# A change to a kernel

A Trainium2 kernel in Tile for eight cores. Each change is traced through the code before it is run; then its result is given, and at the end why.

## The inputs

From the reference program:

~~~python
D_MODEL = 1024
BATCH = 1
SEQ = 512
DEPTH = 2
CHUNK = 64
HEAD_DIM = 64
QBLOCK = 128
ROPE_THETA = 10000.0
EPS = 1e-6
NEG = -1e30
A_HEADS = 8
IDX_HEADS = 4
IDX_DIM = 64
IDX_TOPK_MAX = 256
B_HEADS = 8
B_PAST_CHUNKS = 8
B_REL_CLIP = 256
C_HEADS = 8
D_HEADS = 8
D_KV_HEADS = 2
D_GROUP = D_HEADS // D_KV_HEADS
D_WINDOW = 128
D_WINDOW_CHUNKS = -(-D_WINDOW // CHUNK)
D_FF = 2816
CONV_WIDTH = 3
N_EVEN = (DEPTH + 1) // 2
N_ODD = DEPTH // 2
EVEN_SPLITS = (A_HEADS * HEAD_DIM, A_HEADS * HEAD_DIM, A_HEADS * HEAD_DIM,
               IDX_HEADS * IDX_DIM, IDX_DIM, IDX_HEADS,
               B_HEADS * HEAD_DIM, B_HEADS * HEAD_DIM, B_HEADS * HEAD_DIM)
ODD_SPLITS = (C_HEADS * HEAD_DIM, C_HEADS * HEAD_DIM, C_HEADS * HEAD_DIM, C_HEADS,
              D_HEADS * HEAD_DIM, D_KV_HEADS * HEAD_DIM, D_KV_HEADS * HEAD_DIM)
EVEN_IN = sum(EVEN_SPLITS)
ODD_IN = sum(ODD_SPLITS)
EVEN_OUT = (A_HEADS + B_HEADS) * HEAD_DIM
_drawn_inputs = setup_float32
def setup_float32(seed: int = 0) -> dict:
    key = jax.random.key(0)
    ks = jax.random.split(key, 17)
    f32 = jnp.float32
    nrm = lambda k, shape, s: jax.random.normal(k, shape, f32) * s
    return {
        'x': nrm(ks[0], (BATCH, SEQ, D_MODEL), 1.0),
        'norm_mix_g': 1.0 + nrm(ks[1], (DEPTH, D_MODEL), 0.1),
        'norm_ffn_g': 1.0 + nrm(ks[2], (DEPTH, D_MODEL), 0.1),
        'norm_out_g': 1.0 + nrm(ks[3], (D_MODEL,), 0.1),
        'even_w_in': nrm(ks[4], (N_EVEN, D_MODEL, EVEN_IN), D_MODEL ** -0.5),
        'even_w_out': nrm(ks[5], (N_EVEN, EVEN_OUT, D_MODEL), EVEN_OUT ** -0.5),
        'idx_k_ln_g': 1.0 + nrm(ks[6], (N_EVEN, IDX_DIM), 0.1),
        'idx_k_ln_b': nrm(ks[7], (N_EVEN, IDX_DIM), 0.02),
        'rel_bias': nrm(ks[8], (N_EVEN, B_HEADS, 2 * B_REL_CLIP + 1), 0.5),
        'odd_w_in': nrm(ks[9], (N_ODD, D_MODEL, ODD_IN), D_MODEL ** -0.5),
        'odd_w_out': nrm(ks[10], (N_ODD, ODD_OUT, D_MODEL), ODD_OUT ** -0.5),
        'forget_b': jax.random.uniform(ks[11], (N_ODD, C_HEADS), f32, 1.0, 5.0),
        'sinks': nrm(ks[12], (N_ODD, D_HEADS), 1.0),
        'ffn_w_up': nrm(ks[13], (DEPTH, D_MODEL, 2 * D_FF), D_MODEL ** -0.5),
        'ffn_conv_w': nrm(ks[14], (DEPTH, CONV_WIDTH, 2 * D_FF), CONV_WIDTH ** -0.5),
        'ffn_conv_b': nrm(ks[15], (DEPTH, 2 * D_FF), 0.02),
        'ffn_w_down': nrm(ks[16], (DEPTH, D_FF, D_MODEL), D_FF ** -0.5),
    }
def setup_float32(seed=0):
    import zlib
    import numpy as np
    out = dict(_drawn_inputs(seed))
    spreads = {}
    factors = {'idx_k_ln_b': 4.264, 'sinks': 8.0}
    for name, (base, spread) in spreads.items():
        noise = np.random.default_rng([zlib.crc32(name.encode()), seed]).standard_normal(out[name].shape)
        drawn = base * np.exp(spread * noise) if base else spread * noise
        out[name] = jnp.asarray(drawn.astype(out[name].dtype))
    for name, factor in factors.items():
        out[name] = (out[name] * factor).astype(out[name].dtype)
    return out
def setup_inputs():
    return {k: jnp.asarray(v).astype(jnp.bfloat16) for k, v in setup_float32(0).items()}
~~~

## The kernel

This version passes the check below. Parts that the changes do not touch are left out, as marked.

~~~python
import numpy as np
import ml_dtypes
from concourse import mybir, bass
BF = mybir.dt.bfloat16
F32 = mybir.dt.float32
AF = mybir.ActivationFunctionType
ALU = mybir.AluOpType
AX = mybir.AxisListType
RG = [list(range(8))]
NEG = -1e30
EPS = 1e-6
FP = 118
STAG = 5
WAIT0 = 6
WAIT1 = 2
MASKWAIT = 1
PE_G = True
PE_U = True
def input_shard_spec():
    c = ("core_a", "core_b", "hbm")
    return {
        "norm_ffn_g": (None, c),
        "even_w_out": (None, None, c),
        "odd_w_out": (None, None, c),
        "ffn_w_down": (None, None, c),
        "forget_b": (None, c),
        "sinks": (None, c),
        "rel_bias": (None, c, None),
    }
def _tables():
    inv = 1.0 / (10000.0 ** (np.arange(0, 64, 2, dtype=np.float32) / 64))
    ang = np.arange(512, dtype=np.float32)[:, None] * inv[None, :]
    c, s = np.cos(ang), np.sin(ang)
    return np.concatenate([c, c, -s, s], axis=1).astype(np.float32)
def kernel(tc, ins, outs):
    nc = tc.nc
# ... lines 37 to 42 left out
    p = np.arange(128)
    ident_np = np.eye(128, dtype=np.float32)
    tri_np = (p[:, None] <= p[None, :]).astype(np.float32)
    causal_np = np.where(p[None, :] <= p[:, None], 0.0, NEG).astype(np.float32)
# ... lines 47 to 56 left out
    with (
        tc.sbuf_pool(name="wt", bufs=1) as wt,
        tc.sbuf_pool(name="gx", bufs=1) as gx,
        tc.sbuf_pool(name="wk", bufs=2) as wk,
        tc.sbuf_pool(name="sm", bufs=4) as sm,
        tc.psum_pool(name="psum", bufs=8) as psp,
        tc.tile_pool(name="dr", bufs=1, space=bass.MemoryType.DRAM) as dr,
    ):
        maskG = gx.tile([128, 3, 512], BF, name="maskG")
        yG = [gx.tile([128, 8, 128], BF, name=f"yG{b}") for b in range(4)]
        Gx = [[gx.tile([128, 8, 65], F32, name=f"G{b}{i}") for i in range(2)] for b in range(4)]
        aG = [gx.tile([128, 8, 3, 128], BF, name=f"aG{b}") for b in range(4)]
        allg = [maskG[:]] + [t[:] for t in yG] + [t[:] for g in Gx for t in g] + [t[0:FP] for t in aG]
        with tc.collective(replica_groups=RG, shared_outs=allg, sems=33) as cc:
            body(locals())
def body(v):
    tc, nc, ins, out, pid, cc = (v[k] for k in ("tc", "nc", "ins", "out", "pid", "cc"))
    wt, wk, sm, psp, dr = (v[k] for k in ("wt", "wk", "sm", "psp", "dr"))
    maskG, yG, Gx, aG = (v[k] for k in ("maskG", "yG", "Gx", "aG"))
    rope_d, adm_d, cbf_d, tri_d, ropeb_d = (v[k] for k in ("rope_d", "adm_d", "cbf_d", "tri_d", "ropeb_d"))
    dma = nc.sync.dma_start
    nsem = [0]
    def gather(dst, src, pattern, **sizes):
        s = cc.sems[nsem[0]]
        nsem[0] += 1
        inc = cc.remote_dma_broadcast_einops(dst, src, remote_sem=s, repeat=pattern, sizes=sizes or None)
        cc.wait_inc(s, inc, acquire=[dst])
    ixc = tc.sbuf_pool(name="ix", bufs=1)
    ix = ixc.__enter__()
    xpc = tc.sbuf_pool(name="xp", bufs=1)
    xp = xpc.__enter__()
    xt = xp.tile([128, 4, 1024], BF, name="xt")
    cbf = wt.tile([128, 896], BF, name="cbf")
    gv = wt.tile([12, 128], BF, name="gv")
# ... lines 91 to 99 left out
    rdram = dr.tile([1, 768], BF, name="rdram")
    adma(out=rdram[0:1, 0:513], in_=ins["rel_bias"][0])
    adma(out=rdram[0:1, 513:768].rearrange("o (i u) -> o i u", u=1), in_=bass.AP(ins["rel_bias"], 512, [[513, 1], [0, 255], [1, 1]]))
    wi0 = ix.tile([128, 8, 324], BF, name="wi0")
    dma(out=wi0[:], in_=ins["even_w_in"][0][:, 1536:1860].rearrange("(a p) d -> p a d", p=128))
    lnr = ix.tile([128, 2, 64], BF, name="lnr")
# ... lines 106 to 108 left out
    tC = ix.tile(B4, F32, name="tC")
    tD = ix.tile(B4, F32, name="tD")
    rope = ix.tile([128, 4, 128], F32, name="rope")
    dma(out=rope[:], in_=rope_d[:, :].rearrange("(b p) d -> p b d", p=128))
    ropeq = ix.tile([48, 128], F32, name="ropeq")
    adm = ix.tile([128, 256], BF, name="adm")
    nc.gpsimd.memset(adm[:], 0.0)
    gvo = wt.tile([4, 128], BF, name="gvo")
    dma(out=gvo[0:1, :], in_=ins["norm_mix_g"][1:2, bass.ds(pid * 128, 128)])
# ... lines 118 to 122 left out
    win = [wt.tile([128, 8, 384], BF, name="win0"), wt.tile([128, 8, 385], BF, name="win1")]
    def load_cols(dst, src, off):
        n = dst.shape[-1]
        dma(out=dst, in_=src[:, bass.ds(off, n)].rearrange("(a p) d -> p a d", p=128))
    ropeb = wt.tile([128, 4, 128], BF, name="ropeb")
    dma(out=ropeb[:], in_=ropeb_d[:, :].rearrange("(b p) d -> p b d", p=128))
    dma(out=cbf[:, 128:896], in_=cbf_d[:, 128:896])
    cv = wt.tile([16, 354], BF, name="cv")
# ... lines 131 to 136 left out
    xo = wt.tile([128, 4, 128], BF, name="xo")
    dma(out=xo[:], in_=ins["x"][0][:, bass.ds(pid * 128, 128)].rearrange("(b p) d -> p b d", p=128))
    toep = wt.tile([128, 512], BF, name="toep")
    dma(out=toep[:], in_=bass.AP(rdram[:].tensor, rdram[:].offset + 129, [[1, 128], [1, 512]]))
    wup, wdn = [None, None], [None, None]
    def load_out(name, t):
        src = ins[name][0]
        dma(out=t[0:64], in_=src[0:512, :].rearrange("(a p) d -> p a d", p=64))
        dma(out=t[64:128], in_=src[512:1024, :].rearrange("(a p) d -> p a d", p=64))
    def load_up(l, pool):
        wup[l] = pool.tile([128, 8, 2, 354], BF, name=f"wup{l}")
        nc.gpsimd.memset(wup[l][:, :, :, 352:354], 0.0)
        for g in range(2):
            dma(out=wup[l][:, :, g, 0:352], in_=ins["ffn_w_up"][l][:, bass.ds(pid * 352 + 2816 * g, 352)].rearrange("(a p) d -> p a d", p=128))
    def load_dn(l, pool):
        wdn[l] = pool.tile([128, 8, 3, 128], BF, name=f"wdn{l}")
        src = ins["ffn_w_down"][l].rearrange("(r f) d -> r f d", r=8)
        for r in range(8):
            dma(out=wdn[l][0:117, r], in_=src[r, 0:351, :].rearrange("(p m) d -> p m d", m=3))
        dma(out=wdn[l][117:118, :, 0, :], in_=src[:, 351:352, :].rearrange("r o d -> o r d"))
    wout = [wt.tile([128, 8, 128], BF, name=f"wout{l}") for l in range(2)]
# ... lines 158 to 165 left out
    fb = wt.tile([128, 1], BF, name="fb")
    dma(out=fb[:], in_=bass.AP(ins["forget_b"], 0, [[0, 128], [1, 1]]))
    sk = wt.tile([1, 1], BF, name="sk")
    dma(out=sk[:], in_=ins["sinks"][:, :])
    tri = wt.tile([128, 128], F32, name="tri")
# ... lines 171 to 174 left out
    onesb = wt.tile([128, 128], BF, name="onesb")
    nc.vector.memset(onesb[:], 1.0)
    mhalf = wt.tile([128, 4], F32, name="mhalf")
    nc.vector.memset(mhalf[:], -0.5)
    onesf = wt.tile([128, 128], F32, name="onesf")
    nc.vector.memset(onesf[:], 1.0)
    tpx = psp.tile([128, 1024], BF, name="tp", tag="ps")
    nc.tensor.transpose(tpx[:, 0:8], gv[0:8, :], cbf[0:8, 0:8])
    gcol = wt.tile([128, 8], F32, name="gcol")
    nc.vector.tensor_scalar(out=gcol[:], in0=tpx[:, 0:8], scalar1=32.0, scalar2=None, op0=ALU.mult)
    G0 = wt.tile([128, 4, 8, 128], BF, name="G0")
    ss0 = wt.tile([128, 4], F32, name="ss0")
    rs0 = wt.tile([128, 4], F32, name="rs0")
    hqa = wt.tile([128, 8, 48], BF, name="hqa")
    for b in range(4):
        tp = psp.tile([128, 1024], BF, name="tp", tag="ps")
# ... lines 191 to 199 left out
    for b in range(4):
        junk = wk.tile([128, 1024], BF, name="ob")
# ... lines 202 to 212 left out
    def rope_ops(eng, dst, x, tab, shape, name, dt):
        A = (xq if dt == F32 else wk).tile([128] + shape, dt, name=name + "A")[:x.shape[0]]
        B = (xq if dt == F32 else wk).tile([128] + shape, dt, name=name + "B")[:x.shape[0]]
        bc = lambda t, n: t.unsqueeze(1).to_broadcast([x.shape[0], shape[0], n])
        eng.tensor_tensor(out=A, in0=x, in1=bc(tab[:, 0:64], 64), op=ALU.mult)
        eng.tensor_tensor(out=B[:, :, 0:32], in0=x[:, :, 32:64], in1=bc(tab[:, 64:96], 32), op=ALU.mult)
        eng.tensor_tensor(out=B[:, :, 32:64], in0=x[:, :, 0:32], in1=bc(tab[:, 96:128], 32), op=ALU.mult)
        eng.tensor_tensor(out=dst, in0=A, in1=B, op=ALU.add)
    def emit_index():
        pki = psp.tile([128, 512], F32, name="pm", tag="ps")
# ... lines 223 to 225 left out
        pq = psp.tile([128, 512], F32, name="pm", tag="ps")
        for a in range(8):
            nc.tensor.matmul(pq[0:48, 0:324], lhsT=hqa[:, a, :], rhs=wi0[:, a, :], start=(a == 0), stop=(a == 7))
        tpc = psp.tile([128, 1024], BF, name="tp", tag="ps")
# ... lines 230 to 232 left out
        ksum = sm.tile([128, 4], F32, name="ksum")
        nc.vector.tensor_reduce(out=ksum[:], in_=pk3, axis=AX.X, op=ALU.add)
        kc = ix.tile(B4, F32, name="kc")
        nc.vector.scalar_tensor_tensor(out=kc[:], in0=ksum[:].unsqueeze(2).to_broadcast(B4), scalar=-1.0 / 64, in1=pk3, op0=ALU.mult, op1=ALU.add)
        ksq = ix.tile(B4, F32, name="ksq")
        kg = ix.tile(B4, F32, name="kg")
# ... lines 239 to 241 left out
        kB = ix.tile(B4, F32, name="kB")
        pool.tensor_tensor(out=kB[:, :, lo], in0=kg[:, :, hi], in1=rope[:, :, 64:96], op=ALU.mult)
        pool.tensor_tensor(out=kB[:, :, hi], in0=kg[:, :, lo], in1=rope[:, :, 96:128], op=ALU.mult)
        kA = ix.tile(B4, F32, name="kA")
        nc.vector.tensor_tensor(out=kA[:], in0=kg[:], in1=rope[:, :, 0:64], op=ALU.mult)
        nc.vector.tensor_scalar(out=ss0[:], in0=ss0[:], scalar1=1024 * EPS, scalar2=None, op0=ALU.add)
        ve = sm.tile([128, 4], F32, name="ve")
        kvar = sm.tile([128, 4], F32, name="kvar")
        nc.vector.tensor_reduce(out=kvar[:], in_=ksq[:], axis=AX.X, op=ALU.add)
        nc.vector.tensor_scalar(out=ve[:], in0=ss0[:], scalar1=EPS, scalar2=None, op0=ALU.mult)
        qib = xq.tile([48, 4, 64], BF, name="qib")
        rqA = xq.tile([48, 4, 64], F32, name="rqA")
        rqB = xq.tile([48, 4, 64], F32, name="rqB")
# ... lines 255 to 257 left out
        krs = sm.tile([128, 4], F32, name="krs")
# ... lines 259 to 265 left out
        wq = sm.tile([128, 4], F32, name="wq")
        pool.memset(wq[:], 0.0)
        kib = xq.tile(B4, BF, name="kib")
# ... lines 269 to 272 left out
        tpq = psp.tile([128, 1024], BF, name="tp", tag="ps")
        for i in range(4):
            nc.tensor.transpose(tpq[0:64, 48 * i:48 * i + 48], qib[:, i], cbf[0:48, 0:48])
        tpk = psp.tile([128, 1024], BF, name="tp", tag="ps")
        for b in range(4):
            nc.tensor.transpose(tpk[0:64, 128 * b:128 * b + 128], kib[:, b], ident)
        kiT = xq.tile([64, 512], BF, name="kiT")
        qiT = xq.tile([64, 4, 64], BF, name="qiT")
# ... lines 281 to 284 left out
        sc = xq.tile([128, 256], F32, name="score")
        for h in range(4):
            ps = psp.tile([128, 512], F32, name="pss", tag="ps")
            for u in range(2):
                nc.tensor.matmul(ps[64 * u:64 * u + 64, 0:256], lhsT=qiT[:, h, :], rhs=kiT[:, 256 * u:256 * u + 256], start=True, stop=True)
            rl = xq.tile([128, 256], F32, name="rl", bufs=2)
# ... lines 291 to 293 left out
    def topk(sc, kA):
        scw = xq.tile([128, 256], F32, name="scw")
        tv = xq.tile([128, 128], F32, name="tv")
        for it in range(16):
            src = sc if it == 0 else scw
            t8 = tv[:, 8 * it:8 * it + 8]
            nc.vector.max(out=t8, in_=src[:])
            yield
            if it < 15:
                nc.vector.match_replace(out=scw[:], in_to_replace=t8, in_values=src[:], imm_value=-3e38)
                yield
        hi_v = tv[64:128, :]
        rev = bass.AP(hi_v.tensor, hi_v.offset + 127, [list(hi_v.ap[0]), [-1, 128]])
        mm = xq.tile([64, 128], F32, name="mm")
        nc.vector.tensor_tensor(out=mm[:], in0=tv[0:64, :], in1=rev, op=ALU.max)
        yield
        thr = sm.tile([128, 1], F32, name="thr")
        nc.vector.tensor_reduce(out=thr[0:64], in_=mm[:], axis=AX.X, op=ALU.min)
        yield
        nc.vector.tensor_copy(out=thr[64:128], in_=thr[0:64])
        yield
        gt = kA[:].rearrange("p b d -> p (b d)")
        eq = xq.tile([128, 256], F32, name="eq")
        cg = sm.tile([128, 1], F32, name="cg")
        ce = sm.tile([128, 1], F32, name="ce")
        nc.vector.tensor_scalar(out=gt, in0=sc[:], scalar1=thr[:], scalar2=0.0, op0=ALU.is_gt, op1=ALU.add, accum_out=cg[:])
        nc.vector.tensor_scalar(out=eq[:], in0=sc[:], scalar1=thr[:], scalar2=0.0, op0=ALU.is_equal, op1=ALU.add, accum_out=ce[:])
        off = sm.tile([128, 1], F32, name="off")
        nc.vector.tensor_tensor(out=off[0:64], in0=cg[0:64], in1=cg[64:128], op=ALU.add)
        nc.vector.tensor_scalar(out=gt, in0=gt, scalar1=-NEG, scalar2=NEG, op0=ALU.mult, op1=ALU.add)
        nc.vector.tensor_tensor(out=off[64:128], in0=off[0:64], in1=ce[0:64], op=ALU.add)
        yield
        nc.vector.tensor_tensor_scan(out=scw[:], data0=eq[:], data1=eq[:], initial=off[:], op0=ALU.add, op1=ALU.bypass)
        yield
        nc.vector.scalar_tensor_tensor(out=eq[:], in0=scw[:], scalar=128.0, in1=eq[:], op0=ALU.is_le, op1=ALU.mult)
        yield
        mk = wt.tile([128, 256], BF, name="mk")
        nc.vector.scalar_tensor_tensor(out=mk[:], in0=eq[:], scalar=-NEG, in1=gt, op0=ALU.mult, op1=ALU.add)
        s_ = cc.sems[nsem[0]]
        nsem[0] += 1
        inc = 0
        for h in range(2):
            inc += cc.remote_dma_broadcast_einops(maskG[:, :, 256 * h:256 * h + 256], mk[64 * h:64 * h + 48, :], remote_sem=s_, repeat="R (b j) k -> S (R j) b k", sizes=dict(b=3))
        cc.wait_inc(s_, inc, acquire=[maskG[:]])
    def emit_hres():
        tpx = psp.tile([128, 1024], BF, name="tp", tag="ps")
        for b in range(4):
            nc.tensor.transpose(tpx[:, 128 * b:128 * b + 128], xo[:, b, :], ident)
        nc.tensor.transpose(tpx[:, 512:515], gvo[0:3, :], cbf[0:3, 0:3])
        nc.scalar.copy(out=hres[:], in_=tpx[:, 0:512])
        nc.scalar.activation(out=gown[:], in_=tpx[:, 512:515], func=AF.Copy, scale=32.0)
    hres = wt.tile([128, 512], F32, name="hres")
    gown = wt.tile([128, 3], F32, name="gown")
    cvT = wt.tile([128, 3, 16], F32, name="cvT")
    GS = [g for g, on in ((0, PE_G), (1, PE_U)) if on]
    diag = [wt.tile([128, max(len(GS), 1), 3, 4, FP], BF, name=f"diag{l}") for l in range(2)]
    def build_diag(l, eng):
        for gi, g in enumerate(GS):
            for m in range(3):
                for t in range(4):
                    r = (l * 3 + t) * 2 + g if t < 3 else 12 + 2 * l + g
                    eng.tensor_scalar(out=diag[l][0:FP, gi, m, t, :], in0=ident[0:FP, 0:FP], scalar1=cvT[0:FP, m, r:r + 1], scalar2=1.0, op0=ALU.mult, op1=ALU.mult)
                    yield
    qT = [wt.tile([128, 512], BF, name=f"qT{l}") for l in range(2)]
    kT = [wt.tile([128, 512], BF, name=f"kT{l}") for l in range(2)]
    qkv = [wt.tile([128, 4, 384], BF, name=f"qkv{l}") for l in range(2)]
    hs = [wt.tile([128, 6, 514], BF, name=f"hs{l}") for l in range(2)]
    for l in range(2):
        nc.gpsimd.memset(hs[l][:, :, 0:2], 0.0)
    nlf = wt.tile([128, 4], F32, name="nlf")
    nlfs = wt.tile([128, 4], F32, name="nlfs")
    negF = wt.tile([33, 512], BF, name="negF")
    nc.gpsimd.memset(negF[:], 0.0)
    def mm_in(l, b, G):
        ps = psp.tile([128, 512], F32, name="pm", tag="ps")
        N = 384 + l
        for a in range(8):
            nc.tensor.matmul(ps[:, 0:N], lhsT=G[:, a, 0:128], rhs=win[l][:, a, 0:N], start=(a == 0), stop=(a == 7))
        return ps
    def in_proj(l, b, G, rs):
        ps = mm_in(l, b, G)
        yield
        yield from pace(5)
        if l == 1:
            z = sm.tile([128, 1], F32, name="z")
            nc.vector.scalar_tensor_tensor(out=z[:], in0=ps[:, 384:385], scalar=rs, in1=fb[:], op0=ALU.mult, op1=ALU.add)
        nc.scalar.activation(out=qkv[l][:, b, :], in_=ps[:, 0:384], func=AF.Copy, scale=rs)
        yield
        if l == 1:
            mz = sm.tile([128, 1], F32, name="mz")
            nc.vector.tensor_scalar(out=mz[:], in0=z[:], scalar1=0.0, scalar2=None, op0=ALU.min)
            az = sm.tile([128, 1], F32, name="az")
            nc.scalar.activation(out=az[:], in_=z[:], func=AF.Abs)
            u = sm.tile([128, 1], F32, name="u")
            nc.scalar.activation(out=u[:], in_=az[:], func=AF.Exp, scale=-1.0)
            ln = sm.tile([128, 1], F32, name="ln")
            nc.scalar.activation(out=ln[:], in_=u[:], func=AF.Ln, bias=1.0)
        x = qkv[l][:, b, 0:256].rearrange("p (s h d) -> p s h d", s=2, h=2)[:, :, l, :]
        rope_ops(nc.vector if l else nc.gpsimd, x, x, ropeb[:, b, :], [2, 64], "rp", BF)
        yield
        if l == 0:
            yield from pace(2)
        tp = psp.tile([128, 1024], BF, name="tp", tag="ps")
        nc.tensor.transpose(tp[:, 0:128], qkv[l][:, b, 0:128], ident)
        nc.tensor.transpose(tp[:, 128:256], qkv[l][:, b, 128:256], ident)
        yield
        if l == 0:
            nc.scalar.activation(out=qT[l][:, 128 * b:128 * b + 128], in_=tp[:, 0:128], func=AF.Copy, scale=0.125)
        else:
            nc.vector.tensor_scalar(out=qT[l][:, 128 * b:128 * b + 128], in0=tp[:, 0:128], scalar1=0.125, scalar2=None, op0=ALU.mult)
        nc.scalar.copy(out=kT[l][:, 128 * b:128 * b + 128], in_=tp[:, 128:256])
        if l == 1:
            nc.vector.tensor_tensor(out=nlf[:, b:b + 1], in0=ln[:], in1=mz[:], op=ALU.subtract)
            yield
            pf = psp.tile([128, 512], F32, name="pa", tag="ps")
            if b:
                nc.tensor.matmul(pf[0:1, 0:128], lhsT=nlfs[:, b - 1:b], rhs=onesf[:], start=True, stop=False)
            nc.tensor.matmul(pf[0:1, 0:128], lhsT=nlf[:, b:b + 1], rhs=tri[:], start=(b == 0), stop=True)
            if b == 0:
                nc.vector.tensor_copy(out=nlfs[:, 0:1], in_=nlf[:, 0:1])
            else:
                nc.vector.tensor_tensor(out=nlfs[:, b:b + 1], in0=nlfs[:, b - 1:b], in1=nlf[:, b:b + 1], op=ALU.add)
            yield
            cols = slice(128 * b, 128 * b + 128)
            nc.vector.tensor_copy(out=negF[0:1, cols], in_=pf[0:1, 0:128])
            nc.vector.tensor_tensor(out=negF[32:33, cols], in0=pf[0:1, 0:128], in1=negF[0:1, cols], op=ALU.subtract)
        yield
    def scores(l, b, hd):
        s = psp.tile([128, 512], F32, name="pss", tag="ps")
        p0 = 64 * hd
        n = 128 * (b + 1)
        nx, k0 = n, 0
        qs = qT[l][p0:p0 + 64, 128 * b:128 * b + 128]
        if l == 0 and hd == 0:
            msk = chunkm if b == 0 else maskG[:, b - 1, 0:n]
            nc.tensor.matmul(s[:, 0:n], lhsT=qs, rhs=kT[l][p0:p0 + 64, 0:n], start=True, stop=False)
            nc.tensor.matmul(s[:, 0:n], lhsT=ident, rhs=msk, start=False, stop=True)
        elif l == 0:
            nc.tensor.matmul(s[:, 0:n], lhsT=qs, rhs=kT[l][p0:p0 + 64, 0:n], start=True, stop=False)
            for c in range(b + 1):
                d = b - c
                nc.tensor.matmul(s[:, 128 * c:128 * c + 128], lhsT=toep[:, 128 * d:128 * d + 128], rhs=anti, start=False, stop=(c == b))
        elif hd == 0:
            nc.tensor.matmul(s[:, 0:n], lhsT=qs, rhs=kT[l][p0:p0 + 64, 0:n], start=True, stop=False)
            nc.tensor.matmul(s[:, n - 128:n], lhsT=ident, rhs=causal, start=False, stop=False)
            nc.tensor.matmul(s[:, 0:n], lhsT=onesb[0:33, :], rhs=negF[:, 0:n], start=False, stop=True)
        else:
            k0 = max(b - 1, 0)
            n = 128 * (b + 1 - k0)
            nx = n + 1
            nc.tensor.matmul(s[:, 0:n], lhsT=ident, rhs=winm[:, 256 - n:256], start=True, stop=False)
            nc.tensor.matmul(s[:, 0:n], lhsT=qs, rhs=kT[l][p0:p0 + 64, 128 * k0:128 * k0 + n], start=False, stop=False)
            nc.tensor.matmul(s[:, n:n + 1], lhsT=onesb[0:1, :], rhs=sk[:], start=False, stop=True)
        return s, n, nx, k0
    def attend(l, b, heads, y, act_scale=False):
        sc = []
        for hd in heads:
            sc.append(scores(l, b, hd))
            yield
        Ps = []
        rsum = sm.tile([128, 2], F32, name="rsum", bufs=8)
        for i, (s, n, nx, k0) in enumerate(sc):
            mx = sm.tile([128, 1], F32, name="mx")
            nc.vector.tensor_reduce(out=mx[:], in_=s[:, 0:nx], axis=AX.X, op=ALU.max, negate=True)
            P = wk.tile([128, 520], BF, name="P", bufs=3)
            nc.scalar.activation(out=P[:, 0:nx], in_=s[:, 0:nx], func=AF.Exp, bias=mx[:], accum_out=rsum[:, i:i + 1])
            Ps.append(P)
            yield
        yield
        tp = psp.tile([128, 1024], BF, name="tp", tag="ps")
        PT = wk.tile([128, 1024], BF, name="PT", bufs=3)
        c0 = 0
        for i, (s, n, nx, k0) in enumerate(sc):
            for k in range(n // 128):
                nc.tensor.transpose(tp[:, c0 + 128 * k:c0 + 128 * k + 128], Ps[i][:, 128 * k:128 * k + 128], ident)
            c0 += n
        yield
        nc.scalar.copy(out=PT[:, 0:c0], in_=tp[:, 0:c0])
        ri = sm.tile([128, 2], F32, name="ri")
        nc.vector.reciprocal(out=ri[:, 0:len(heads)], in_=rsum[:, 0:len(heads)])
        yield
        o = psp.tile([128, 512], F32, name="pa", tag="ps")
        c0 = 0
        for i, (s, n, nx, k0) in enumerate(sc):
            hd, nb = heads[i], n // 128
            for k in range(nb):
                nc.tensor.matmul(o[:, 64 * i:64 * i + 64], lhsT=PT[:, c0 + 128 * k:c0 + 128 * k + 128], rhs=qkv[l][:, k0 + k, 256 + 64 * hd:320 + 64 * hd], start=(k == 0), stop=(k == nb - 1))
            c0 += n
        yield
        for i, hd in enumerate(heads):
            if act_scale:
                nc.scalar.activation(out=y[:, 64 * hd:64 * hd + 64], in_=o[:, 64 * i:64 * i + 64], func=AF.Copy, scale=ri[:, i:i + 1])
            else:
                nc.vector.tensor_scalar(out=y[:, 64 * hd:64 * hd + 64], in0=o[:, 64 * i:64 * i + 64], scalar1=ri[:, i:i + 1], scalar2=None, op0=ALU.mult)
        yield
    def send_y(b, y):
        tp = psp.tile([128, 1024], BF, name="tp", tag="ps")
        nc.tensor.transpose(tp[:, 0:128], y[:], ident)
        yield
        ym = wk.tile([128, 128], BF, name="ym")
        nc.scalar.copy(out=ym[:], in_=tp[:, 0:128])
        gather(yG[b][:], ym[:], "R p f -> S p R f")
        for _ in range(WAIT[0]):
            yield
    def send_h(b, gc, G):
        msg = wk.tile([128, 65], F32, name="msg")
        h = hres[:, 128 * b:128 * b + 128]
        sq = wk.tile([128, 128], BF, name="sq")
        nc.scalar.activation(out=sq[:], in_=h, func=AF.Square)
        nc.vector.tensor_scalar(out=msg[:, 0:64].bitcast(BF), in0=h, scalar1=gc, scalar2=None, op0=ALU.mult)
        yield
        ps = psp.tile([128, 512], F32, name="pa", tag="ps")
        nc.tensor.matmul(ps[:, 0:1], lhsT=sq[:], rhs=onesb[:, 0:1], start=True, stop=True)
        yield
        nc.vector.tensor_scalar(out=msg[:, 64:65], in0=ps[:, 0:1], scalar1=128 * EPS, scalar2=None, op0=ALU.add)
        gather(G[:], msg[:], "R p f -> S p R f")
        for _ in range(WAIT[0]):
            yield
    def out_proj(l, b):
        o = psp.tile([128, 512], F32, name="pa", tag="ps")
        for a in range(8):
            nc.tensor.matmul(o[:, 0:128], lhsT=wout[l][:, a, :], rhs=yG[b][:, a, :], start=(a == 0), stop=(a == 7))
        yield
        hb = hres[:, 128 * b:128 * b + 128]
        nc.vector.tensor_tensor(out=hb, in0=o[:, 0:128], in1=hb, op=ALU.add)
    def rstd(G):
        ss = sm.tile([128, 1], F32, name="ss")
        nc.vector.tensor_reduce(out=ss[:], in_=G[:, :, 64:65].rearrange("p a b -> p (a b)"), axis=AX.X, op=ALU.add)
        r = sm.tile([128, 1], F32, name="rstd", bufs=8)
        nc.gpsimd.tensor_tensor(out=r[:], in0=ss[:], in1=mhalf[:, 0:1], op=ALU.pow)
        return r[:]
    def ffn(l, b, Gf):
        G = Gf[:].bitcast(BF)
        c0 = 2 + 128 * b
        def up(g):
            ps = psp.tile([128, 512], F32, name="pm", tag="ps")
            for m in range(3):
                for a in range(8):
                    nc.tensor.matmul(ps[0:FP, 128 * m:128 * m + 128], lhsT=wup[l][:, a, g, m:354:3], rhs=G[:, a, 0:128], start=(a == 0), stop=(a == 7))
            return ps
        def evac(g, ps):
            nc.vector.tensor_tensor(out=hs[l][0:FP, 3 * g:3 * g + 3, c0:c0 + 128], in0=ps[0:FP, 0:384].rearrange("p (w f) -> p w f", w=3),
                                    in1=rb[0:FP].unsqueeze(1).to_broadcast([FP, 3, 128]), op=ALU.mult)
        def conv(g):
            cp = psp.tile([128, 512], F32, name="pm", tag="ps")
            for m in range(3):
                ccv = cp[0:FP, 128 * m:128 * m + 128]
                for t in (3, 0, 1, 2):
                    src = onesb[0:FP, :] if t == 3 else hs[l][0:FP, 3 * g + m, 128 * b + t:128 * b + t + 128]
                    nc.tensor.matmul(ccv, lhsT=diag[l][0:FP, GS.index(g), m, t, :], rhs=src, start=(t == 3), stop=(t == 2))
            return cp
        while lock[0] not in (None, b):
            yield
        lock[0] = b
        def tap(g, m, t):
            r = (l * 3 + t) * 2 + g
            return hs[l][0:FP, 3 * g + m, 128 * b + t:128 * b + t + 128], cvT[0:FP, m, r:r + 1]
        def conv_vec(g):
            cp = wk.tile([128, 384], F32, name=f"cp{g}")
            for m in range(3):
                src, w = tap(g, m, 2)
                nc.scalar.activation(out=cp[0:FP, 128 * m:128 * m + 128], in_=src, func=AF.Identity, scale=w, bias=cvT[0:FP, m, 12 + 2 * l + g:13 + 2 * l + g])
            yield
            for m in range(3):
                for t in (1, 0):
                    src, w = tap(g, m, t)
                    cs = cp[0:FP, 128 * m:128 * m + 128]
                    nc.vector.scalar_tensor_tensor(out=cs, in0=src, scalar=w, in1=cs, op0=ALU.mult, op1=ALU.add)
            return cp
        rs = rstd(Gf)
        p0 = up(0)
        yield
        dgr = wk.tile([128, 128], BF, name="dgr")
        nc.vector.tensor_scalar(out=dgr[:], in0=ident, scalar1=rs, scalar2=None, op0=ALU.mult)
        rp = psp.tile([128, 512], F32, name="pa", tag="ps")
        nc.tensor.matmul(rp[:, 0:128], lhsT=onesb[:], rhs=dgr[:], start=True, stop=True)
        p1 = up(1)
        rb = wk.tile([128, 128], F32, name="rb")
# ... lines 572 to 574 left out
        if PE_G:
            evac(1, p1)
            cg = conv(0)
        else:
            cg = yield from conv_vec(0)
            evac(1, p1)
        yield
        th = wk.tile([128, 384], BF, name="th")
        nc.scalar.activation(out=th[0:FP], in_=cg[0:FP, 0:384], func=AF.Tanh, scale=0.5)
        if PE_U:
            cu = conv(1)
        else:
            cu = yield from conv_vec(1)
        yield
        a1 = wk.tile([128, 384], BF, name="a1")
        nc.vector.scalar_tensor_tensor(out=a1[0:FP], in0=th[0:FP], scalar=1.0, in1=cg[0:FP, 0:384], op0=ALU.add, op1=ALU.mult)
        yield
        act = wk.tile([128, 3, 128], BF, name="act")
        nc.vector.tensor_tensor(out=act[0:FP].rearrange("p m f -> p (m f)"), in0=a1[0:FP], in1=cu[0:FP, 0:384], op=ALU.mult)
        lock[0] = None
        gather(aG[b][0:FP], act[0:FP], "R p m f -> S p R m f")
        for _ in range(WAIT[0] + 1):
            yield
    KT = [(r, m, FP if m == 0 else FP - 1) for r in range(8) for m in range(3)]
    def down(l, b):
        o = psp.tile([128, 512], F32, name="pa", tag="ps")
        for i, (r, m, K) in enumerate(KT):
            nc.tensor.matmul(o[:, 0:128], lhsT=wdn[l][0:K, r, m, :], rhs=aG[b][0:K, r, m, :], start=(i == 0), stop=(i == 23))
        yield
        hb = hres[:, 128 * b:128 * b + 128]
        nc.vector.scalar_tensor_tensor(out=hb, in0=o[:, 0:128], scalar=0.5, in1=hb, op0=ALU.mult, op1=ALU.add)
    def final(b, hbf):
        o = psp.tile([128, 512], F32, name="pa", tag="ps")
        nc.tensor.matmul(o[:, 0:128], lhsT=hbf, rhs=ident2, start=True, stop=False)
        for i, (r, m, K) in enumerate(KT):
            nc.tensor.matmul(o[:, 0:128], lhsT=aG[b][0:K, r, m, :], rhs=wdn[1][0:K, r, m, :], start=False, stop=(i == 23))
        yield
        msg = wk.tile([128, 65], F32, name="msg")
        junk = wk.tile([128, 128], BF, name="sq")
        s1 = sm.tile([128, 1], F32, name="s1")
        nc.scalar.activation(out=junk[:], in_=o[:, 0:128], func=AF.Square, scale=0.5, accum_out=s1[:])
        nc.vector.tensor_scalar(out=msg[:, 0:64].bitcast(BF), in0=o[:, 0:128], scalar1=0.5, scalar2=None, op0=ALU.mult)
        yield
        nc.vector.tensor_scalar(out=msg[:, 64:65], in0=s1[:], scalar1=128 * EPS, scalar2=None, op0=ALU.add)
        G = Gx[b][1]
        gather(G[:], msg[:], "R p f -> S p R f")
        for _ in range(WAIT[0]):
            yield
        r = rstd(G)
        yield
        ob = wk.tile([128, 1024], BF, name="ob")
        nc.vector.scalar_tensor_tensor(out=ob[:].rearrange("p (a f) -> p a f", a=8), in0=G[:].bitcast(BF)[:, :, 0:128], scalar=r, in1=gout[:].rearrange("p (a f) -> p a f", a=8), op0=ALU.mult, op1=ALU.mult)
        dma(out=out[0][128 * b:128 * b + 128, :], in_=ob[:])
    lock = [None]
    WAIT = [WAIT0]
    early = [True]
    def pace(n):
        for _ in range(n):
            if not early[0]:
                return
            yield
    hbf = wt.tile([128, 4, 128], BF, name="hbf")
    ys = {}
    def pre(b):
        yield from in_proj(0, b, G0[:, b], rs0[:, b:b + 1])
        ys[b] = wk.tile([128, 128], BF, name="y", bufs=4)
        yield from attend(0, b, (1,), ys[b], True)
    def main(b):
        yield from attend(0, b, (0,), ys[b], b == 0)
        yield from send_y(b, ys[b])
        yield from out_proj(0, b)
        yield from send_h(b, gown[:, 1:2], Gx[b][0])
        yield from ffn(0, b, Gx[b][0])
        yield from down(0, b)
        yield from send_h(b, gown[:, 0:1], Gx[b][1])
        r = rstd(Gx[b][1])
        yield from in_proj(1, b, Gx[b][1][:].bitcast(BF), r)
        y = wk.tile([128, 128], BF, name="y", bufs=4)
        yield from attend(1, b, (1, 0), y)
        yield from send_y(b, y)
        yield from out_proj(1, b)
        nc.scalar.copy(out=hbf[:, b, :], in_=hres[:, 128 * b:128 * b + 128])
        yield from send_h(b, gown[:, 2:3], Gx[b][0])
        yield from ffn(1, b, Gx[b][0])
        yield from final(b, hbf[:, b, :])
    def chain(*gs):
        for g in gs:
            yield from g
    def delay(n):
        for _ in range(n):
            yield
    live = []
    def rounds(n=None, until=None):
        k = 0
        while live and (n is None or k < n):
            for g in list(live):
                try:
                    next(g)
                except StopIteration:
                    live.remove(g)
                    if g is until:
                        return
            k += 1
    E = mybir.EngineType
    with tc.manual_schedule(engines={E.PE, E.DVE, E.Activation, E.Pool}):
        sc, kA = emit_index()
        for _ in build_diag(0, nc.gpsimd):
            pass
        emit_hres()
        nc.gpsimd.memset(toep[0:64, 0:64], NEG)
        tk = topk(sc, kA)
        live += [tk, chain(pre(0), main(0)), chain(delay(5), pre(1)), chain(delay(9), pre(2)), chain(delay(13), pre(3)),
                 chain(delay(20), build_diag(1, nc.gpsimd))]
        rounds(until=tk)
        WAIT[0] = WAIT1
        early[0] = False
        xqc.__exit__(None, None, None)
        ixc.__exit__(None, None, None)
        latec = tc.sbuf_pool(name="late", bufs=1)
        late = latec.__enter__()
        gout = late.tile([128, 1024], BF, name="gout")
        dma(out=gout[:], in_=bass.AP(ins["norm_out_g"], 0, [[0, 128], [1, 1024]]))
        nc.vector.tensor_scalar(out=gout[:], in0=gout[:], scalar1=32.0, scalar2=None, op0=ALU.mult)
        rounds(MASKWAIT)
        for b in range(1, 4):
            live.append(main(b))
            rounds(STAG if b < 3 else None)
        latec.__exit__(None, None, None)
~~~

## The check

Each version is built for the chip and then run in the instruction-level simulator with its race detector on. The run must end, and the outputs must be finite and agree with the reference within bounds. A version can fail by a data race, a semaphore race, a deadlock, NaN or inf, wrong values, a read of memory that it has not written, or a refusal by the build. The simulator fills memory that was never written with NaN and refuses most reads of bytes that still belong to an earlier tile. Tile gives a tile its slot at its first write; tiles of one tag take their slots in the order in which the code first writes them, while other ready work may be reordered; a deadlock over slots is found when the kernel is built.

## Change 1, to the kernel above

~~~diff
--- before.py
+++ after.py
@@ -10,10 +10,8 @@
 NEG = -1e30
 EPS = 1e-6
 FP = 118
-STAG = 5
-WAIT0 = 6
-WAIT1 = 2
-MASKWAIT = 1
+MSG_LAT = 2.2
+ACT_LAT = 4.0
 PE_G = True
 PE_U = True
 def input_shard_spec():
@@ -69,11 +67,83 @@
         allg = [maskG[:]] + [t[:] for t in yG] + [t[:] for g in Gx for t in g] + [t[0:FP] for t in aG]
         with tc.collective(replica_groups=RG, shared_outs=allg, sems=33) as cc:
             body(locals())
+class Engine:
+    def __init__(self, real, key, log):
+        self._real, self._key, self._log = real, key, log
+    def __getattr__(self, name):
+        call = getattr(self._real, name)
+        if not callable(call) or name == "dma_start":
+            return call
+        def wrapped(*args, **kw):
+            out = kw.get("out", args[0] if args else None)
+            cols = 1
+            src = kw.get("in_", kw.get("in0"))
+            for ap in (out, src):
+                c = 1
+                for d in getattr(ap, "shape", (1,))[1:]:
+                    c *= int(d)
+                cols = max(cols, c)
+            if self._key == "PE":
+                w = kw.get("lhsT", args[2] if len(args) > 2 else None)
+                c = 1
+                for d in out.shape[1:]:
+                    c *= int(d)
+                cost = 0.00055 * max(c, 48) * (4 if getattr(w, "dtype", BF) == F32 else 1)
+            elif self._key == "ACT":
+                cost = 0.1 + 0.00078 * cols + 0.09 * ("accum_out" in kw)
+                if kw.get("func") == AF.Ln:
+                    cost += 2.6
+            elif self._key == "DVE":
+                cost = 0.062 + 0.00104 * cols
+            else:
+                cost = 0.5 if kw.get("op") == ALU.pow else 0.12 + 0.002 * cols
+            self._log.append((self._key, cost))
+            return call(*args, **kw)
+        return wrapped
+class Core:
+    def __init__(self, nc, log):
+        self._nc = nc
+        self.tensor = Engine(nc.tensor, "PE", log)
+        self.scalar = Engine(nc.scalar, "ACT", log)
+        self.vector = Engine(nc.vector, "DVE", log)
+        self.gpsimd = Engine(nc.gpsimd, "POOL", log)
+    def __getattr__(self, name):
+        return getattr(self._nc, name)
+class Plan:
+    HOP = {"PE": 0.2, "ACT": 0.18, "DVE": 0.13, "POOL": 0.15}
+    def __init__(self, log):
+        self.log, self.free, self.live = log, dict.fromkeys(self.HOP, 0.0), []
+    def add(self, gen, ready=0.0):
+        self.live.append([ready, len(self.live), gen])
+    def run(self, until=None):
+        while self.live:
+            item = min(self.live, key=lambda x: (x[0], x[1]))
+            del self.log[:]
+            try:
+                extra = next(item[2]) or 0.0
+                done = False
+            except StopIteration:
+                extra, done = 0.0, True
+            t, last = item[0], None
+            for key, cost in self.log:
+                if last not in (None, key):
+                    t += self.HOP[last]
+                t = max(t, self.free[key]) + cost
+                self.free[key], last = t, key
+            if last is not None:
+                t += self.HOP[last]
+            item[0] = t + extra
+            if done:
+                self.live = [x for x in self.live if x is not item]
+                if item[2] is until:
+                    return t
 def body(v):
     tc, nc, ins, out, pid, cc = (v[k] for k in ("tc", "nc", "ins", "out", "pid", "cc"))
     wt, wk, sm, psp, dr = (v[k] for k in ("wt", "wk", "sm", "psp", "dr"))
     maskG, yG, Gx, aG = (v[k] for k in ("maskG", "yG", "Gx", "aG"))
     rope_d, adm_d, cbf_d, tri_d, ropeb_d = (v[k] for k in ("rope_d", "adm_d", "cbf_d", "tri_d", "ropeb_d"))
+    log = []
+    nc = Core(nc, log)
     dma = nc.sync.dma_start
     nsem = [0]
     def gather(dst, src, pattern, **sizes):
@@ -373,7 +443,6 @@
     def in_proj(l, b, G, rs):
         ps = mm_in(l, b, G)
         yield
-        yield from pace(5)
         if l == 1:
             z = sm.tile([128, 1], F32, name="z")
             nc.vector.scalar_tensor_tensor(out=z[:], in0=ps[:, 384:385], scalar=rs, in1=fb[:], op0=ALU.mult, op1=ALU.add)
@@ -391,8 +460,6 @@
         x = qkv[l][:, b, 0:256].rearrange("p (s h d) -> p s h d", s=2, h=2)[:, :, l, :]
         rope_ops(nc.vector if l else nc.gpsimd, x, x, ropeb[:, b, :], [2, 64], "rp", BF)
         yield
-        if l == 0:
-            yield from pace(2)
         tp = psp.tile([128, 1024], BF, name="tp", tag="ps")
         nc.tensor.transpose(tp[:, 0:128], qkv[l][:, b, 0:128], ident)
         nc.tensor.transpose(tp[:, 128:256], qkv[l][:, b, 128:256], ident)
@@ -493,8 +560,7 @@
         ym = wk.tile([128, 128], BF, name="ym")
         nc.scalar.copy(out=ym[:], in_=tp[:, 0:128])
         gather(yG[b][:], ym[:], "R p f -> S p R f")
-        for _ in range(WAIT[0]):
-            yield
+        yield MSG_LAT
     def send_h(b, gc, G):
         msg = wk.tile([128, 65], F32, name="msg")
         h = hres[:, 128 * b:128 * b + 128]
@@ -507,8 +573,7 @@
         yield
         nc.vector.tensor_scalar(out=msg[:, 64:65], in0=ps[:, 0:1], scalar1=128 * EPS, scalar2=None, op0=ALU.add)
         gather(G[:], msg[:], "R p f -> S p R f")
-        for _ in range(WAIT[0]):
-            yield
+        yield MSG_LAT
     def out_proj(l, b):
         o = psp.tile([128, 512], F32, name="pa", tag="ps")
         for a in range(8):
@@ -543,7 +608,7 @@
                     nc.tensor.matmul(ccv, lhsT=diag[l][0:FP, GS.index(g), m, t, :], rhs=src, start=(t == 3), stop=(t == 2))
             return cp
         while lock[0] not in (None, b):
-            yield
+            yield 0.3
         lock[0] = b
         def tap(g, m, t):
             r = (l * 3 + t) * 2 + g
@@ -593,8 +658,7 @@
         nc.vector.tensor_tensor(out=act[0:FP].rearrange("p m f -> p (m f)"), in0=a1[0:FP], in1=cu[0:FP, 0:384], op=ALU.mult)
         lock[0] = None
         gather(aG[b][0:FP], act[0:FP], "R p m f -> S p R m f")
-        for _ in range(WAIT[0] + 1):
-            yield
+        yield ACT_LAT
     KT = [(r, m, FP if m == 0 else FP - 1) for r in range(8) for m in range(3)]
     def down(l, b):
         o = psp.tile([128, 512], F32, name="pa", tag="ps")
@@ -618,21 +682,13 @@
         nc.vector.tensor_scalar(out=msg[:, 64:65], in0=s1[:], scalar1=128 * EPS, scalar2=None, op0=ALU.add)
         G = Gx[b][1]
         gather(G[:], msg[:], "R p f -> S p R f")
-        for _ in range(WAIT[0]):
-            yield
+        yield MSG_LAT
         r = rstd(G)
         yield
         ob = wk.tile([128, 1024], BF, name="ob")
         nc.vector.scalar_tensor_tensor(out=ob[:].rearrange("p (a f) -> p a f", a=8), in0=G[:].bitcast(BF)[:, :, 0:128], scalar=r, in1=gout[:].rearrange("p (a f) -> p a f", a=8), op0=ALU.mult, op1=ALU.mult)
         dma(out=out[0][128 * b:128 * b + 128, :], in_=ob[:])
     lock = [None]
-    WAIT = [WAIT0]
-    early = [True]
-    def pace(n):
-        for _ in range(n):
-            if not early[0]:
-                return
-            yield
     hbf = wt.tile([128, 4, 128], BF, name="hbf")
     ys = {}
     def pre(b):
@@ -660,21 +716,6 @@
     def chain(*gs):
         for g in gs:
             yield from g
-    def delay(n):
-        for _ in range(n):
-            yield
-    live = []
-    def rounds(n=None, until=None):
-        k = 0
-        while live and (n is None or k < n):
-            for g in list(live):
-                try:
-                    next(g)
-                except StopIteration:
-                    live.remove(g)
-                    if g is until:
-                        return
-            k += 1
     E = mybir.EngineType
     with tc.manual_schedule(engines={E.PE, E.DVE, E.Activation, E.Pool}):
         sc, kA = emit_index()
@@ -683,20 +724,21 @@
         emit_hres()
         nc.gpsimd.memset(toep[0:64, 0:64], NEG)
         tk = topk(sc, kA)
-        live += [tk, chain(pre(0), main(0)), chain(delay(5), pre(1)), chain(delay(9), pre(2)), chain(delay(13), pre(3)),
-                 chain(delay(20), build_diag(1, nc.gpsimd))]
-        rounds(until=tk)
-        WAIT[0] = WAIT1
-        early[0] = False
+        plan = Plan(log)
+        plan.add(tk)
+        plan.add(chain(pre(0), main(0)), 0.3)
+        for b in range(1, 4):
+            plan.add(pre(b), 0.3 + 0.5 * b)
+        plan.add(build_diag(1, nc.gpsimd), 8.0)
+        t = plan.run(until=tk)
         xqc.__exit__(None, None, None)
         ixc.__exit__(None, None, None)
         latec = tc.sbuf_pool(name="late", bufs=1)
         late = latec.__enter__()
         gout = late.tile([128, 1024], BF, name="gout")
         dma(out=gout[:], in_=bass.AP(ins["norm_out_g"], 0, [[0, 128], [1, 1024]]))
-        nc.vector.tensor_scalar(out=gout[:], in0=gout[:], scalar1=32.0, scalar2=None, op0=ALU.mult)
-        rounds(MASKWAIT)
+        nc.gpsimd.tensor_scalar(out=gout[:], in0=gout[:], scalar1=32.0, scalar2=1.0, op0=ALU.mult, op1=ALU.mult)
         for b in range(1, 4):
-            live.append(main(b))
-            rounds(STAG if b < 3 else None)
+            plan.add(main(b), t + MSG_LAT + 0.01 * b)
+        plan.run()
         latec.__exit__(None, None, None)
~~~

### Trace

1. Hunks in order.
- Constants: `STAG`, `WAIT0`, `WAIT1`, `MASKWAIT` go; `MSG_LAT = 2.2` and `ACT_LAT = 4.0` come.
- `Engine` and `Core` wrap `nc` and log a cost per call; `Plan` always advances the generator with the smallest modelled time.
- `body`: `nc = Core(nc, log)`.
- `in_proj`: both `pace` waits go.
- `send_y`, `send_h`, `ffn`, `final`: counted yields become one yield with a latency; the lock loop yields 0.3.
- `WAIT`, `early`, `pace`, `delay`, `rounds` go.
- Driver: `pre(1..3)` at 0.8, 1.3, 1.8; `gout` scaling moves to gpsimd with a second mult; `main(1..3)` start at `t + MSG_LAT + 0.01 * b`. Touched through order: PSUM tag "ps" (8), `wk` tags with 2 slots (`msg`, `sq`, `ym`, `act`), `P`/`PT` (3), `y` (4), `hs`, `kT`, `negF`.

2. Does the wrapper alter an instruction? `return call(*args, **kw)` forwards the arguments unchanged, and `dma_start` is returned bare. The PE branch reads `out.shape`; matmul and transpose give out as `args[0]`. `sync` falls through `Core.__getattr__`. Only the order of emission changes.

3. Is the moved `gout` operation legal? It is SBUF to SBUF in bf16 on GpSimd, with no PSUM operand. The bytes come from the `dma(out=gout[:], ...)` one line earlier; multiplication by 1.0 changes nothing.

4. Semaphores: one for the mask, and per block two `send_y`, three `send_h`, two act gathers and one in `final`, so 1 + 4·8 = 33 = `sems=33`. Each gather takes its own index, so no wait can be met by another gather's increment.

5. Do the `pre` generators keep block order? `attend(0, b, ...)` reads `kT[0]` for blocks 0..b. Modelled input projections cost 8·0.211 = 1.69 on PE, so their events land at 2.19, 3.88, 5.57, 7.26. The rope steps follow on Pool, the transposes on PE, and the `kT` copies are emitted at about 7.40, 7.54, 7.89 and 9.8. Scores are emitted at 8.24, 8.64, 9.04 and about 11.4. Each block's scores come after all the copies they need. `P` has 3 slots: the first block's transposes (9.38) are emitted before the third exp (9.66). `ys[b]` exists before `main(b)` starts.

6. `build_diag(1)` starts at 8.0 and has 24 steps of about 0.5, ending around 20 or somewhat later. Its reader `ffn(1, 0)` follows a whole layer with several latencies of 2.2 and 4.0, so the writes come first.

7. The driver's second phase. `topk` has 31 selection steps of 0.328 + 0.13, then about 3 more; with shared DVE time `t` is near 21. `main(0)` is then near its first `send_h`. Mains 1, 2 and 3 begin 0.01 apart, where the old code put `rounds(STAG)`, five rounds, between them. Question: which two-slot tag has a tile whose first write and final release lie on opposite sides of a yield?

8. `send_h` does. Its first step writes `msg[:, 0:64]` with `nc.vector.tensor_scalar`. Then come a yield, a PE matmul, a yield, and `nc.vector.tensor_scalar(out=msg[:, 64:65], ...)` followed by `gather(G[:], msg[:], ...)`. The tag "msg" sits in `wk`, `bufs=2`. A slot is therefore freed only after a later DVE write and the gather. Should three blocks emit their first writes before block 1's second write, DVE reaches msg 3 and needs a slot whose release requires a DVE instruction queued behind it.

9. Times through attention. With time 0 at the start of main 1, the score steps end on PE at 0.28, 0.70 and 1.27. Softmax follows at 1.51, 2.17 and 2.96. Those gaps alone would spread the blocks, but `Plan` keeps one `free` per engine and never fills a hole. `main(0)` enters `ffn` about then; `up(0)` books 24·0.0704 = 1.69 on PE, `up(1)` the same, and the DVE use that follows in that step pushes its `free` later as well. Taking `main(0)` at about 1.6, the three blocks queue behind those bookings and emerge from the `y` scaling around 7.4, 7.75 and 7.9. The left-out lines of `ffn` shift these numbers slightly. The blocks are bunched within about 0.5, in order.

10. `send_y` adds a short transpose, a copy and the same 2.2 for each, so `out_proj` is entered close together. Each has eight matmuls of 0.0704 = 0.563 on PE. The events after it are T, T+0.563 and T+1.126, since PE is what separates them.

11. The next step runs on without a yield: the `hb` add on DVE (0.195), hop 0.13, Square on ACT (0.2), hop 0.18, `msg[:, 0:64]` on DVE (0.195), hop 0.13, total 1.03. Emission by smallest time:
- T: block 1 first msg write, slot A.
- T+0.563: block 2 first msg write, slot B.
- T+1.03: block 1 matmul into `ps`, 0.026 + 0.2, next event T+1.256.
- T+1.126: block 3 first msg write, no slot free.
- T+1.256: block 1 `msg[:, 64:65]` and gather.
Block 3's write precedes block 1's second write by 0.13. Later DVE booking only makes block 1's follow-up later.

12. Can the engine reorder its way out? `tc.manual_schedule(engines={E.PE, E.DVE, E.Activation, E.Pool})` holds DVE in emission order, and the Trainium skill's PSUM page calls the VectorE queue strict FIFO. Slots of one tag go in the order of first writes. So DVE waits at msg 3 for slot A; A waits for block 1's gather; the gather waits for `msg[:, 64:65]`, behind msg 3 on DVE. This is a closed cycle.

13. Does the previous order avoid it? Five rounds separated the blocks, and the msg window is two rounds, so at most one or two were open. The separation went with `rounds(STAG if b < 3 else None)`.

14. Remaining places. `sq` has two slots too, but its reader is a PE matmul, so the third ACT Square need not wait on ACT. `ym` is written and gathered in one step. The `hs` halo in `ffn(l, b)` needs block b-1 first, and `lock` only excludes, it does not order; the bunching keeps 1, 2, 3 in order in the estimate above, so nothing is established there. PSUM could reach 3 tiles in `ffn` plus 2 per score pair, but consumers sit on other engines.

15. Weighing. The halo order is only possible; the msg cycle follows from near-simultaneous starts, PE spacing of 0.563 and a 1.256 window against two slots. The margin is 0.13 and the arrival times are estimates, which leaves some doubt. The expected result is a slot deadlock, found while the kernel is built.

Verdict before the run: it deadlocks (chance of passing: 21 in 100).

### Result

The version deadlocked.

~~~text
concourse.bass_interp.DeadlockException: Deadlock detected!
Tile msg_1027 (needed by I-1030, InstTensorScalarPtr from kernel.py::101) is waiting for a slot of tag 'msg' (without tag= or offset=, a tile's tag is its name) of pool 'wk' (bufs=2); all of that tag's slots are held by msg_1015, msg_1020.
If the tiles on a line above must be live at the same time, raise bufs= for their tag or give some of them another tag.
Core 0, ins I-1031, InstTensorScalarPtr from kernel.py::101 deadlocked waiting for instruction I-1030, InstTensorScalarPtr from kernel.py::101 to start in instruction I-1031
Core 0, ins I-1032, InstRemoteDMABroadcastHostgenTriggerAnt from kernel.py::152 deadlocked waiting for instruction I-1031, InstTensorScalarPtr from kernel.py::101 to complete in instruction I-1032
Core 0, ins I-1033, InstRemoteWaitInc from kernel.py::153 deadlocked waiting for instruction I-1032, InstRemoteDMABroadcastHostgenTriggerAnt from kernel.py::152 to complete in instruction I-1033
Core 0, ins I-1063, InstTensorScalarPtr from kernel.py::101 deadlocked waiting for instruction I-1031, InstTensorScalarPtr from kernel.py::101 to start in instruction I-1063
Core 0, ins I-1069, InstRemoteDMABroadcastHostgenTriggerAnt from kernel.py::152 deadlocked waiting for instruction I-1068, InstTensorScalarPtr from kernel.py::101 
~~~

## Trying a fix

Step 11 found it: msg_1027, needed by I-1030, is block 3's tile; msg_1015 and msg_1020 are blocks 1 and 2. I-1031 is the second write, feeding send I-1032. Both msg writes must share one step, also in `final`. Step 14's unordered `lock` needs a turn.

~~~diff
--- before.py
+++ after.py
@@ -567,9 +567,9 @@
         sq = wk.tile([128, 128], BF, name="sq")
         nc.scalar.activation(out=sq[:], in_=h, func=AF.Square)
-        nc.vector.tensor_scalar(out=msg[:, 0:64].bitcast(BF), in0=h, scalar1=gc, scalar2=None, op0=ALU.mult)
         yield
         ps = psp.tile([128, 512], F32, name="pa", tag="ps")
         nc.tensor.matmul(ps[:, 0:1], lhsT=sq[:], rhs=onesb[:, 0:1], start=True, stop=True)
         yield
+        nc.vector.tensor_scalar(out=msg[:, 0:64].bitcast(BF), in0=h, scalar1=gc, scalar2=None, op0=ALU.mult)
         nc.vector.tensor_scalar(out=msg[:, 64:65], in0=ps[:, 0:1], scalar1=128 * EPS, scalar2=None, op0=ALU.add)
         gather(G[:], msg[:], "R p f -> S p R f")
@@ -608,5 +608,5 @@
                     nc.tensor.matmul(ccv, lhsT=diag[l][0:FP, GS.index(g), m, t, :], rhs=src, start=(t == 3), stop=(t == 2))
             return cp
-        while lock[0] not in (None, b):
+        while lock[0] not in (None, b) or turn[l] != b:
             yield 0.3
         lock[0] = b
@@ -658,4 +658,5 @@
         nc.vector.tensor_tensor(out=act[0:FP].rearrange("p m f -> p (m f)"), in0=a1[0:FP], in1=cu[0:FP, 0:384], op=ALU.mult)
         lock[0] = None
+        turn[l] += 1
         gather(aG[b][0:FP], act[0:FP], "R p m f -> S p R m f")
         yield ACT_LAT
@@ -678,6 +679,6 @@
         s1 = sm.tile([128, 1], F32, name="s1")
         nc.scalar.activation(out=junk[:], in_=o[:, 0:128], func=AF.Square, scale=0.5, accum_out=s1[:])
+        yield
         nc.vector.tensor_scalar(out=msg[:, 0:64].bitcast(BF), in0=o[:, 0:128], scalar1=0.5, scalar2=None, op0=ALU.mult)
-        yield
         nc.vector.tensor_scalar(out=msg[:, 64:65], in0=s1[:], scalar1=128 * EPS, scalar2=None, op0=ALU.add)
         G = Gx[b][1]
@@ -690,4 +691,5 @@
         dma(out=out[0][128 * b:128 * b + 128, :], in_=ob[:])
     lock = [None]
+    turn = [0, 0]
     hbf = wt.tile([128, 4, 128], BF, name="hbf")
     ys = {}
~~~

With both writes and the gather emitted in one step, every holder of a msg slot has its release emitted before the next tile's first write, so two slots suffice and no space is added. `turn` makes block b's halo follow block b-1 and cannot circle, since b-1 never waits for b. In `final`, `o` stays in PSUM one step longer. Remaining risk: another shared tag, such as "ps", `P` or `sq`, may cycle under the new order. Chance of passing: 73 in 100.

The patched version passed the check.

The run shows that the whole patch passes the check, and by the code emitting both msg writes with the gather in one step removes this cycle; the patched version was not run on a chip. "Both msg writes must share one step" is too strong: more slots could also serve. The message names no blocks, so "is block 3's tile" and "are blocks 1 and 2" rest on the estimate of step 11. "b-1 never waits for b" is false: `ffn(1, b-1)` can wait for the lock of `ffn(0, b)`, which is then released. No run tested `turn` or the `final` hunk alone.

## Why change 1 failed

The deciding rule comes from the code and the message: `tc.manual_schedule` lists DVE, so a write that waits for a slot blocks the later DVE write that would free one. The lines of `send_h` also stand in the first passing kernel. There `rounds(STAG if b < 3 else None)` started mains 1 to 3 five rounds apart, against a two-round window.

On a chip. The build stops while the instructions are being ordered, so no program exists and nothing reaches a chip.

The trace in hindsight. The forecast of a deadlock was right. Steps 8, 11 and 12 decided it: the two-slot tag, the third first write ahead of the second write, and ordered DVE. If tiles and instructions share one counter, as they appear to, 1024 and 1025 fit the first call's `ps` tile and its matmul, which supports that order.

The PSUM reason in step 14 is too weak. In `ffn`, `p0` is written on PE before a yield, and the `evac` that releases it reads `rb`, which likely depends on the `rp` matmul on PE in the next step; the lines between are left out. A consumer on another engine therefore does not by itself rule out a cycle through PE.

The arrival times in steps 7 and 9 are estimates, step 9 partly through left-out `ffn` lines, and step 13's count of open windows was not traced in full. The deadlock does not measure the margin of 0.13. The patched version passed with `turn` added, so its run does not show whether the halo order of step 14 would have held without it, and passing does not settle the PSUM doubt for other orders.

To carry over. When a change alters how generators interleave on manually ordered engines, check each tag whose tile is first written in one step and released in a later one, where the release depends, directly or through other engines, on an instruction queued behind a later first write of that tag: its `bufs` must cover the windows that can be open together, or the window must be closed within one step.
